# A change to a kernel

A Trainium2 kernel in raw Bass. Each change is traced through the code before it is run; then its result is given, and at the end why.

## The inputs

From the reference program:

~~~python
D_MODEL = 1024
BATCH = 1
SEQ = 512
DEPTH = 1
DEC_BATCH = 1
DEC_SEQ = 1024
PAST_LEN = 128
N_MEM = 256
GRID_W = 64
HEAD_DIM = 64
D_MIX = D_MODEL
D_SGU = D_MIX // 2
SGU_HEADS = D_SGU // HEAD_DIM
D_NA = D_MIX - D_SGU
NA_HEADS = D_NA // HEAD_DIM
D_IN = 2 * D_SGU + 3 * D_NA
CHUNK = 128
NA_KH_MAX = 8
NA_KW = 16
NA_QCOLS = 16
NA_KCOLS = 2 * NA_KW
N_COL_BLOCKS = GRID_W // NA_QCOLS
XA_HEADS = 4
XA_HEAD_DIM = 128
D_XA = XA_HEADS * XA_HEAD_DIM
N_GROUPS = 4
EXPERTS_PER_GROUP = 8
N_EXPERTS = N_GROUPS * EXPERTS_PER_GROUP
TOP_K_IN_GROUP = 2
D_EXPERT = 128
EPS = 1e-6
kernel_name = 'hymba_gmlp_natten_hmoe_encoder'
_drawn_inputs = setup_inputs
def setup_inputs(seed: int = 0) -> dict:
    key = jax.random.key(seed)
    ks = jax.random.split(key, 32)
    nrm = lambda k, shape, s: jax.random.normal(k, shape, jnp.float32) * s
    gain = lambda k, shape: 1.0 + 0.02 * jax.random.normal(k, shape, jnp.float32)
    L = DEPTH
    return {
        'x_prompt': nrm(ks[0], (BATCH, SEQ, D_MODEL), 1.0),
        'x_sample': nrm(ks[1], (DEC_BATCH, DEC_SEQ, D_MODEL), 1.0),
        'mem_prompt': nrm(ks[2], (BATCH, N_MEM, D_MODEL), 1.0),
        'mem_sample': nrm(ks[3], (DEC_BATCH, N_MEM, D_MODEL), 1.0),
        'g_mix': gain(ks[4], (L, D_MODEL)),
        'w_in': nrm(ks[5], (L, D_MODEL, D_IN), D_MODEL ** -0.5),
        'g_sgu_v': gain(ks[6], (L, D_SGU)),
        'sgu_w': nrm(ks[7], (L, SGU_HEADS, CHUNK, CHUNK), CHUNK ** -0.5),
        'sgu_b': 1.0 + nrm(ks[8], (L, SGU_HEADS, CHUNK), 0.02),
        'na_rpb': nrm(ks[9], (L, NA_HEADS, 2 * NA_KH_MAX - 1, 2 * NA_KW - 1), 0.1),
        'g_out_a': gain(ks[10], (L, D_SGU)),
        'g_out_b': gain(ks[11], (L, D_NA)),
        'w_out': nrm(ks[12], (L, D_MIX, D_MODEL), D_MIX ** -0.5),
        'g_xattn': gain(ks[13], (L, D_MODEL)),
        'g_mem': gain(ks[14], (L, D_MODEL)),
        'w_xq': nrm(ks[15], (L, D_MODEL, D_XA), D_MODEL ** -0.5),
        'w_xkv': nrm(ks[16], (L, D_MODEL, 2 * D_XA), D_MODEL ** -0.5),
        'w_xo': nrm(ks[17], (L, D_XA, D_MODEL), D_XA ** -0.5),
        'g_moe': gain(ks[18], (L, D_MODEL)),
        'w_router_group': nrm(ks[19], (L, D_MODEL, N_GROUPS), D_MODEL ** -0.5),
        'w_router_expert': nrm(ks[20], (L, D_MODEL, N_EXPERTS), D_MODEL ** -0.5),
        'w_exp_gate': nrm(ks[21], (L, N_EXPERTS, D_MODEL, D_EXPERT), D_MODEL ** -0.5),
        'w_exp_up': nrm(ks[22], (L, N_EXPERTS, D_MODEL, D_EXPERT), D_MODEL ** -0.5),
        'w_exp_down': nrm(ks[23], (L, N_EXPERTS, D_EXPERT, D_MODEL), D_EXPERT ** -0.5),
        'g_final': gain(ks[24], (D_MODEL,)),
    }
def setup_inputs(seed=0):
    import zlib
    import numpy as np
    out = dict(_drawn_inputs(seed))
    spreads = {}
    factors = {'g_sgu_v': 3.302,
     'sgu_b': 3.382,
     'g_out_a': 2.897,
     'g_out_b': 2.825,
     'g_xattn': 8.0,
     'g_mem': 5.429,
     'g_final': 8.114,
     'g_moe': 8.0}
    for name, (base, spread) in spreads.items():
        noise = np.random.default_rng([zlib.crc32(name.encode()), seed]).standard_normal(out[name].shape)
        drawn = base * np.exp(spread * noise) if base else spread * noise
        out[name] = __import__('jax').numpy.asarray(drawn.astype(out[name].dtype))
    for name, factor in factors.items():
        out[name] = (out[name] * factor).astype(out[name].dtype)
    return out
~~~

## The kernel

This version passes the check below. Parts that the changes do not touch are left out, as marked.

~~~python
import concourse.bass as bass
from concourse import mybir
from contextlib import ExitStack
F32 = mybir.dt.float32
F32R = mybir.dt.float32r
I32 = mybir.dt.int32
ALU = mybir.AluOpType
ACT = mybir.ActivationFunctionType
AX = mybir.AxisListType.X
P = 128
D = 1024
KT = D // P
SEQ_P, SEQ_S = 512, 1024
T = SEQ_P + SEQ_S
NT = T // P
CH = 512
NCH = T // CH
N_MEM = 256
HALF = 512
NH = 8
# ... lines 21 to 29 left out
XH = 4
NG, EPG = 4, 8
NE = NG * EPG
FE = 128
# ... lines 34 to 37 left out
NA_GROUPS = [((0, 1), 4, False), ((0, 1), 0, False),
# ... lines 39 to 44 left out
def hymba_encoder(nc, a, y_prompt, y_sample):
    ctx = ExitStack()
    with ctx:
# ... lines 48 to 52 left out
        def at(kb, *shape, dt=F32):
            used[0] += 1
            base = nc.sbuf_base + (-nc.sbuf_base) % 32
            return nc.alloc_sbuf_tensor_at(f"at_{kb}_{used[0]}".replace(".", "_"), [P, *shape], dt, offset=base + int(kb * 1024))[:]
        bank = [ctx.enter_context(nc.psum_tensor(f"bank{i}", [P, 512], F32)) for i in range(8)]
# ... lines 58 to 65 left out
        ident = at(192, P)
        small = at(192.5, 384)
        g_mix, g_xattn, g_mem, g_moe, g_out = (small[:, 8 * n:8 * n + 8] for n in range(5))
# ... lines 69 to 76 left out
        w_uvv = [at(16 * n, KT, HALF) for n in range(3)]
        xT = at(48, KT, T)
# ... lines 79 to 83 left out
        v_g, v_n, u_g, mixed, y_a = (at(168 + 2 * n, HALF) for n in range(5))
        y_an = [at(178 + 2 * j, HALF) for j in range(2)]
        v_st = [at(182 + 2 * j, HALF) for j in range(2)]
        sq_junk = at(186, HALF)
        x_junk0, x_junk = at(168, D), at(188, D)
        sgu_nat = at(188, NH, P)
        sgu_wT = at(194, NH, P)
        gv_row = at(198, HALF)
        na_bias = at(96, NPAIR, 3, KREL, KC)
        na_bias_row = at(114, NPAIR, 3, KREL, KC)
        w_qk = [at(132 + 4 * j, KT, P) for j in range(2)]
        w_qk_hi = [at(kb, KT, P, dt=F32R) for kb in (140, 194)]
        w_qk_lo = [at(132 + 4 * j, KT, P, dt=F32R) for j in range(2)]
        xT_hi = at(0, KT, T, dt=F32R)
        xT_lo = at(48, KT, T, dt=F32R)
        bias_src = at(200, 3, 15, KC)
        pad_t = at(206, 96)
        qk = at(144, NH, T)
        vals = at(0, NKG * 4, HALF)
# ... lines 103 to 107 left out
        w_out = [at(48 + 16 * n, KT, HALF) for n in range(2)]
        w_out_hi = [at(kb, KT, HALF, dt=F32R) for kb in (80, 128)]
        w_out_lo = [at(48 + 16 * n, KT, HALF, dt=F32R) for n in range(2)]
        y_cat = [at(96 + 4 * j, D) for j in range(2)]
        x_res = [at(104 + 4 * j, D) for j in range(2)]
        y_T = [at(112 + 4 * j, KT, P) for j in range(2)]
        y_hi = [at(176 + 4 * j, KT, P, dt=F32R) for j in range(2)]
        y_lo = [at(112 + 4 * j, KT, P, dt=F32R) for j in range(2)]
        yb_junk = at(198, HALF)
        mem_in = [at(120 + 4 * j, D) for j in range(2)]
        w_xkv = at(144, KT, D)
        mem_T = at(176, KT, 4 * P)
        k_mem = at(128, XH, 4 * P)
        v_mem = at(136, 4, HALF)
        hs = [at(194 + 4 * j, D) for j in range(2)]
        w_xq = at(80, KT, HALF)
        w_xo = at(144, XH, D)
        h_T = at(176, KT, CH)
        q_x = [at(160, XH, CH), at(96 + 24, XH, CH)]
        p_x = [at(72 + 2 * n, 2, N_MEM) for n in range(4)]
        pT_x = at(96, XH, 2, CH)
        o_T = at(112, XH, CH)
        r_T = [at(168 + 4 * j, KT, P) for j in range(2)]
        w_rt = at(202, KT, NG + NE)
# ... lines 132 to 151 left out
        before = at(182.5, P)
# ... lines 153 to 158 left out
        w_gu = [at(kb, 2, KT, FE) for kb in slots_kb]
        w_dn = [at(kb + 8, D) for kb in slots_kb]
        x_g = [at(144 + 4 * j, D) for j in range(2)]
        x_gT = [at(152 + 4 * j, KT, P) for j in range(2)]
# ... lines 163 to 170 left out
        w_in_here = [sem(f"w_in_here_{n}") for n in range(3)]
        consts_here = sem("consts_here")
        sgu_w_here = sem("sgu_w_here")
        x_here = pair("x_here")
        w_qk_here = pair("w_qk_here")
# ... lines 176 to 182 left out
        sgu_t, sgu_evac = sem("sgu_t"), sem("sgu_evac")
        v_done, u_done, v_gelu, u_gelu, v_sq, v_eps, v_rs, vn_ready, mix_done, mix_bias, ya_mul, ya_sq, ya_eps, ya_rs, yan_ready = (
            sem(n) for n in ("v_done", "u_done", "v_gelu", "u_gelu", "v_sq", "v_eps", "v_rs", "vn_ready", "mix_done",
                             "mix_bias", "ya_mul", "ya_sq", "ya_eps", "ya_rs", "yan_ready"))
        att_done, att_copied = sem("att_done"), sem("att_copied")
        qk_done, qk_evac_v, qk_evac_s = pair("qk_done"), pair("qk_evac_v"), pair("qk_evac_s")
# ... lines 189 to 196 left out
        yT_evac, wo_done, h_added = sem("yT_evac"), sem("wo_done"), pair("h_added")
# ... lines 198 to 203 left out
        route, route_exp, exp_done, chosen, route_const, count_done, slot_ready = (
            sem(n) for n in ("route", "route_exp", "exp_done", "chosen", "route_const", "count_done", "slot_ready"))
# ... lines 206 to 210 left out
            sem(n) for n in ("xgt_done", "xgt_evac", "gu_done", "e_silu", "e_act", "et_done", "et_evac", "y_done", "y_evac_s", "y_evac_v"))
        y_sent, all_sent, unused_filled = pair("y_sent"), sem("all_sent"), sem("unused_filled")
# ... lines 213 to 268 stand in the diff
            order.append(st)
            if st[0] == "S" and st[1] - 1 >= scaled:
                order += [("px", n) for n in range(scaled, st[1])]
                scaled = st[1]
        n_groups = {g: n for n, g in enumerate(groups)}
        n_norms = {g: n for n, g in enumerate(norms)}
# ... lines 275 to 288 left out
                    with eng.If(used > 4 * i + n):
                        body(NE + 4 * i + n, NE // 2 + 2 * i + n // 2, n, NE // RING + i)
# ... lines 291 to 303 stand in the diff
            return 3 + NT + NCH + NH + n
        def split_y(t):
            return 3 + NT + NCH + NH + 2 + t
        def make_hi(act, place, hi, x):
            nc.scalar.activation(hi, x, ACT.Copy).then_inc(hi_made, 1)
        def make_lo(dve, place, lo, x, hi):
            dve.wait_ge(hi_made, place + 1)
            nc.vector.tensor_tensor(lo, x, hi.bitcast(F32), ALU.subtract).then_inc(lo_made, 1)
        def split_products(out, terms):
            for k, (w_hi, w_lo, x_hi, x_lo) in enumerate(terms):
# ... lines 314 to 321 left out
        def tiles(eng, body, pairs=NT // 2):
# ... lines 323 to 338 left out
        def _(sp):
# ... lines 340 to 347 stand in the diff
            sp.dma_start(g_out[:, 0:4], column("g_out_a"), allow_slow_non_contiguous=True).then_inc(consts_here, 16)
# ... lines 349 to 355 stand in the diff
            sp.wait_ge(fill_made, 1)
# ... lines 357 to 363 left out
            for qc in range(QC):
                dst = bias_src[qc:P:QC]
                for kind in range(3):
                    start = (47, 39, 31)[kind] - qc
                    if kind == 0 and qc < 8:
                        d, s = dst[:, 0, :, 0:QC], rpb[:, :, 15 - qc:31 - qc]
                    elif kind == 2 and qc > 8:
                        d, s = dst[:, 2, :, QC:KC], rpb[:, :, 15 - qc:31 - qc]
                    else:
                        d, s = dst[:, kind], pad[:, :, start:start + KC]
# ... lines 374 to 376 left out
            def channel_tiles(i):
                for j in range(2):
                    sp.wait_ge(qk_done[j], i)
                    sp.dma_start(w_qk[j], w_in[:, :, bass.ds(2 * HALF + (2 * i + j) * P, P)]).then_inc(w_qk_here[j], 16)
# ... lines 381 to 386 left out
            sp.wait_ge(att_done, NT)
# ... lines 388 to 400 left out
            for j in range(2):
                sp.wait_ge(v_stored[j], 16 * NT // 2)
                sp.wait_ge(qk_done[j], NH // 2)
# ... lines 404 to 410 left out
            def head_pair(hp):
                for g in range(NKG):
                    sp.wait_ge(o_evac, 4 * (NKG * hp + g + 1))
                    for half in range(2):
                        dst = y_mix[g * GTOK:(g + 1) * GTOK, bass.ds(HALF + (2 * hp + half) * HD, HD)]
                        sp.dma_start(dst.rearrange("(n q) d -> q n d", n=4),
                                     na_o[g % 2][half * HD:(half + 1) * HD]).then_inc(na_stored[g % 2], 16)
# ... lines 418 to 440 left out
            sp.wait_ge(wo_done, NT)
# ... lines 442 to 445 left out
            def load_expert(e, n, used):
                if used is not None:
                    sp.wait_ge(y_done, used)
                one = slice(e, e + 1) if isinstance(e, int) else bass.ds(e, 1)
                sp.dma_start(w_gu[n][:, 0], a["w_exp_gate"][0, one].rearrange("e (k p) f -> p (e k) f", p=P)).then_inc(w_e_here[n], 16)
                sp.dma_start(w_gu[n][:, 1], a["w_exp_up"][0, one].rearrange("e (k p) f -> p (e k) f", p=P)).then_inc(w_e_here[n], 16)
                sp.dma_start(w_dn[n], a["w_exp_down"][0, one].rearrange("e p d -> (e p) d")).then_inc(w_e_here[n], 16)
            sp.wait_ge(mm_done, 2 * XH)
            sp.dma_start(w_xo, a["w_xo"][0].rearrange("(k p) n -> p k n", p=P)).then_inc(w_xo_here, 16)
            for e in (0, 1):
                load_expert(e, e, None)
            first_moe = n_norms["moe", 0]
            for n in range(first_moe, len(norms)):
                t = norms[n][1]
                sp.wait_ge(n_ready, n + 1)
                sp.dma_start(xn_moe[t * P:(t + 1) * P], hs[n % 2]).then_inc(xn_stored[n % 2], 16)
                if t == TPC - 1:
                    sp.wait_ge(mm_done, n_groups["q", NCH - 1, XH - 1] + 1)
                    load_expert(3, 3, None)
            sp.wait_ge(mm_done, len(groups))
            for e in (2, 4, 5, 6, 7):
                load_expert(e, e, None)
            with sp.Fori(0, NE // RING - 1) as r:
                for n in range(RING):
                    load_expert(RING * (r + 1) + n, n, RING * r + n + 1)
            sp.wait_ge(table_ready, 1)
            def load_overflow(b, half, n, r):
                e = sp.value_load(over_e[0:1, bass.ds(b - NE, 1)], min_val=0, max_val=NE - 1)
                load_expert(e, n, b - 3)
            overflow_blocks(sp, load_overflow)
            sp.dma_start(gf_row, a["g_final"].partition_broadcast(P)).then_inc(consts_here, 16)
# ... lines 477 to 487 left out
        def _(pool):
# ... lines 489 to 493 left out
            pool.memset(ident, 0.0).then_inc(ident_made, 1)
            pool.wait_ge(ident_made, 1)
            pool.affine_select(out=ident, in_=ident, compare_op=ALU.not_equal, fill=1.0, base=0,
# ... lines 497 to 528 left out
            pool.wait_ge(att_done, NT)
            pool.memset(na_bias_row, -MASKED).then_inc(bias_neg, 1)
            for j in range(2):
                pool.wait_ge(qk_done[j], NH // 2)
# ... lines 533 to 538 left out
            def head_pair(hp):
                for g in range(NKG):
                    pool.wait_ge(s_done, 2 * (NSTEP * hp + max(2 * g - 2, 0)))
                    for half in range(2):
                        rows = slice(half * HD, (half + 1) * HD)
                        q = qk[rows, hp, g * GTOK:(g + 1) * GTOK].rearrange("p (r n c) -> p n r c", n=4, c=QC)
                        pool.tensor_copy(q_diag[g % 2][rows, :, half], q).then_inc(diag_ready, 1)
# ... lines 546 to 552 left out
            pool.wait_ge(mm_done, n_groups["q", NCH - 1, XH - 1] + 1)
# ... lines 554 to 597 left out
            for t in range(NT):
                if t + 1 < NT:
                    gather_y(t + 1)
                n = len(norms) + t
                rsqrt(4 + n % 2, n_sq, n + 1, n_eps, n + 1, n_rs)
        @blk.scalar
# ... lines 604 to 610 stand in the diff
                nc.scalar.activation(x_junk0 if first else x_junk, x_in[j], ACT.Square,
                                     scale=D ** -0.5, accum_out=ms[:, j:j + 1]).then_inc(x_sq[j], 1)
            def split_w_in(n):
                act.wait_ge(w_in_here[n], 16)
                make_hi(act, W_UVV_PLACE[n], w_uvv_hi[n], w_uvv[n])
# ... lines 616 to 623 stand in the diff
            split_w_in(0)
            split_w_in(2)
            def tile_work(i, j, last):
                t = 2 * i + j
                nxt = (i, 1) if j == 0 else (i + 1, 0)
                if not last:
                    square_x(*nxt)
# ... lines 631 to 635 left out
                nc.scalar.activation(sq_junk, v_g, ACT.Square, scale=HALF ** -0.5,
# ... lines 637 to 640 left out
                if not last:
                    split_x_tile(*nxt)
                act.wait_ge(att_done, t + 1)
                act.wait_ge(v_stored[j], 16 * i)
# ... lines 645 to 650 stand in the diff
                                     accum_out=ms[:, 3:4]).then_inc(ya_sq, 1)
                act.wait_ge(yan_ready, t + 1)
                for r in range(2):
# ... lines 654 to 673 stand in the diff
                    nc.scalar.activation(qk[:, 2 * i + j, CH:2 * CH], bank[3 * j + 1][:], ACT.Copy).then_inc(qk_evac_s[j], 1)
                    if not last:
                        split_w(i + 1, j)
# ... lines 677 to 701 left out
            make_hi(act, split_w_out(0), w_out_hi[0], w_out[0])
            with act.Fori(1, NPAIR) as hp:
                head_pair(hp)
            def square_y(i, j):
                act.wait_ge(y_here[j], 16 * (i + 1))
                act.wait_ge(x_sq[1 - j], NT // 2 + i + j)
                nc.scalar.activation(yb_junk, y_cat[j][:, HALF:], ACT.Square, scale=HALF ** -0.5,
                                     accum_out=ms[:, j:j + 1]).then_inc(x_sq[j], 1)
            def split_y_tile(i, j):
                t = 2 * i + j
                act.wait_ge(yT_evac, 2 * (t + 1))
                make_hi(act, split_y(t), y_hi[j], y_T[j])
# ... lines 714 to 716 left out
            make_hi(act, split_w_out(1), w_out_hi[1], w_out[1])
# ... lines 718 to 724 left out
            def source(n):
                kind, t = norms[n]
                return mem_in[n % 2] if kind == "mem" else H[:, t]
            def wait_source(eng, n):
                kind, t = norms[n]
                if kind == "mem":
                    eng.wait_ge(mem_here[n % 2], 16 * (n // 2 + 1))
                elif kind == "h":
                    eng.wait_ge(h_added[t % 2], 2 * (t // 2 + 1))
                else:
# ... lines 735 to 741 stand in the diff
                    stored = (n - n_norms["moe", 0]) // 2
                    if stored > 0:
# ... lines 744 to 746 left out
                elif what == "S":
# ... lines 748 to 755 left out
                elif what == "PT":
                    c, t, hp = n // 8, (n % 8) // 2, n % 2
                    act.wait_ge(ptx_done, n + 1)
                    if n % 8 == 0 and c > 0:
                        act.wait_ge(mm_done, n_groups["o", c - 1, XH - 1] + 1)
# ... lines 761 to 766 left out
            def expert(b, half, n, r):
# ... lines 768 to 770 left out
                act.wait_ge(y_sent[n % 2], 16 * half)
                nc.scalar.activation(y_st[n % 2][:, 0:HALF], bank[5][:], ACT.Copy).then_inc(y_evac_s, 1)
# ... lines 773 to 783 left out
            for t in range(NT):
# ... lines 785 to 787 left out
                n = len(norms) + t
                nc.scalar.activation(out_st[t % 2], H[:, t], ACT.Square, scale=D ** -0.5,
                                     accum_out=ms[:, 4 + n % 2:5 + n % 2]).then_inc(n_sq, 1)
        @blk.vector
        def _(dve):
# ... lines 793 to 802 stand in the diff
            def evac_xT(i, j):
                dve.wait_ge(xt_done[j], i + 1)
                t = 2 * i + j
                for n in range(2):
# ... lines 807 to 819 stand in the diff
                t = 2 * i + j
                nxt = (i, 1) if j == 0 else (i + 1, 0)
                if not last:
                    scale_x(*nxt)
                dve.wait_ge(v_rs, t + 1)
                dve.wait_ge(mix_done, t)
# ... lines 826 to 831 stand in the diff
                                        sgu_b.unsqueeze(2).to_broadcast([P, NH, HD]), ALU.add).then_inc(mix_bias, 1)
# ... lines 833 to 836 left out
                dve.wait_ge(ya_rs, t + 1)
# ... lines 838 to 854 stand in the diff
                    for n in (0, 2):
                        nc.vector.tensor_copy(qk[:, 2 * i + j, n * CH:(n + 1) * CH], bank[3 * j + n][:]).then_inc(qk_evac_v[j], 1)
                    if not last:
                        split_w(i + 1, j)
# ... lines 859 to 863 left out
            def head_pair(hp):
                base = NSTEP * hp
                def scores(s):
                    keys, first, row_masked = NA_GROUPS[s // 2]
                    width = len(keys) * P
                    kind = s % 2
                    bias = (na_bias_row if row_masked else na_bias)[:, hp, kind:kind + 2, first:first + width // KC]
# ... lines 871 to 888 left out
                def evac_o(s):
# ... lines 890 to 894 left out
                    for half in range(2):
                        rows = slice(half * HD, (half + 1) * HD)
                        o = bank[6 + s % 2][rows, 0:2 * P].rearrange("p (n d) -> p n d", n=2)[:, :, half * HD:(half + 1) * HD]
# ... lines 898 to 907 left out
            make_lo(dve, split_w_out(0), w_out_lo[0], w_out[0], w_out_hi[0])
            with dve.Fori(1, NPAIR) as hp:
                head_pair(hp)
            def scale_y(i, j):
                dve.wait_ge(x_rs[j], NT // 2 + i + 1)
                nc.vector.tensor_scalar(y_cat[j][:, HALF:], y_cat[j][:, HALF:], rs[:, j:j + 1], None, ALU.mult).then_inc(yb_ready[j], 1)
            def gain_evac(dst, n, gain, done):
                g = gain[:, 4 * n:4 * n + 4].unsqueeze(2).to_broadcast([P, 4, P])
# ... lines 916 to 922 stand in the diff
                make_lo(dve, split_y(2 * i + j), y_lo[j], y_T[j], y_hi[j])
# ... lines 924 to 926 left out
            make_lo(dve, split_w_out(1), w_out_lo[1], w_out[1], w_out_hi[1])
            split_y_tile(0, 0)
            def add_rows(i, j, last, last_pair):
                if not last:
                    nxt = (i, 1) if j == 0 else (i + 1, 0)
                    evac_yT(*nxt)
                    split_y_tile(*nxt)
# ... lines 934 to 936 left out
                dve.wait_ge(wo_done, t + 1)
                dve.wait_ge(xr_here[j], 32 * (i + 1))
                for n in range(2):
                    cols = slice(n * HALF, (n + 1) * HALF)
                    nc.vector.tensor_tensor(H[:, t, cols], bank[2 + 2 * j + n][:], x_res[j][:, cols], ALU.add).then_inc(h_added[j], 1)
            out_tiles(dve, add_rows)
            for what, n in order:
                if what == "pre":
                    dve.wait_ge(n_rs, n + 1)
                    src = mem_in[n % 2] if norms[n][0] == "mem" else H[:, norms[n][1]]
                    nc.vector.tensor_scalar(hs[n % 2], src, rs[:, 4 + n % 2:5 + n % 2], None, ALU.mult).then_inc(n_ready, 1)
                elif what == "T":
                    kind, t = norms[n]
                    dve.wait_ge(nt_done, n + 1)
                    if kind == "mem":
                        dst, gain = mem_T[:, :, t * P:(t + 1) * P], g_mem
                    elif kind == "h":
                        if t % TPC == 0 and t > 0:
                            dve.wait_ge(mm_done, n_groups["q", t // TPC - 1, XH - 1] + 1)
                        dst, gain = h_T[:, :, (t % TPC) * P:(t % TPC + 1) * P], g_xattn
                    else:
                        if t >= 2:
                            dve.wait_ge(mm_done, n_groups["route", t - 2] + 1)
# ... lines 960 to 962 left out
                elif what == "mm":
# ... lines 964 to 966 left out
                    if kind == "xo":
                        t, half = which
# ... lines 969 to 992 left out
            def step(ins):
                done[0] += 1
                ins.then_inc(route, 1)
                dve.wait_ge(route, done[0])
# ... lines 997 to 1005 left out
            dve.wait_ge(mm_evac, len(groups))
            dve.wait_ge(mm_done, len(groups))
# ... lines 1008 to 1073 left out
            def expert(b, half, n, r):
# ... lines 1075 to 1080 left out
                dve.wait_ge(y_sent[n % 2], 16 * half)
                nc.vector.tensor_copy(y_st[n % 2][:, HALF:], bank[6][:]).then_inc(y_evac_v, 1)
# ... lines 1083 to 1085 left out
            dve.wait_ge(consts_here, 16 * 9)
# ... lines 1087 to 1093 left out
            for t in range(NT):
                if t + 1 < NT:
                    add_experts(t + 1)
                dve.wait_ge(n_rs, len(norms) + t + 1)
                n = len(norms) + t
                nc.vector.scalar_tensor_tensor(out_st[t % 2], H[:, t], rs[:, 4 + n % 2:5 + n % 2], gf_row, ALU.mult, ALU.mult).then_inc(f_out, 1)
        @blk.tensor
        def _(pe):
            def transposes(banks, src, blocks, done, waits=()):
                for s, w in waits:
                    pe.wait_ge(s, w)
                for k in range(blocks):
# ... lines 1106 to 1117 stand in the diff
                for k in range(KT):
                    last = nc.tensor.transpose(bank[k // 4][:, (k % 4) * P:(k % 4 + 1) * P], x_in[j][:, k * P:(k + 1) * P], ident)
                last.then_inc(xt_done[j], 1)
            def project(i, j, out, n, done):
# ... lines 1122 to 1127 stand in the diff
                pe.wait_ge(lo_made, split_x(t) + 1)
                pe.wait_ge(v_gelu, t)
                project(i, j, bank[2], 1, v_done)
                if first:
# ... lines 1132 to 1136 left out
                elif not last:
                    transpose_x(i + 1, 0)
                if first:
                    pe.wait_ge(lo_made, W_UVV_PLACE[2] + 1)
# ... lines 1141 to 1146 stand in the diff
                                          start=True, stop=True)
                mm.then_inc(mix_done, 1)
            tiles(pe, tile_work)
            pe.wait_ge(mix_bias, NT)
            pe.wait_ge(att_copied, NT)
            def channel_tiles(i):
                for j in range(2):
                    pe.wait_ge(lo_made, split_w_qk(i, j) + 1)
                    pe.wait_ge(qk_evac_v[j], 2 * i)
# ... lines 1156 to 1162 stand in the diff
                    last.then_inc(qk_done[j], 1)
            first_then_loop(pe, NH // 2, channel_tiles)
# ... lines 1165 to 1167 left out
            def head_pair(hp):
# ... lines 1169 to 1182 left out
                def transpose_p(s):
# ... lines 1184 to 1187 left out
                    for n in range(2):
                        for k in range(nk):
                            last = nc.tensor.transpose(bank[4 + n][:, k * P:(k + 1) * P], na_p[s % 2][:, n, k * P:(k + 1) * P], ident)
# ... lines 1191 to 1221 left out
            def out_tile(i, j, last):
# ... lines 1223 to 1229 left out
                for n in range(2):
                    mm = split_products(bank[2 + 2 * j + n][:], [(y_hi[j][:, k], y_lo[j][:, k], w_out_hi[n][:, k], w_out_lo[n][:, k])
                                                                 for k in range(KT)])
                mm.then_inc(wo_done, 1)
# ... lines 1234 to 1236 left out
            for what, n in stages:
# ... lines 1238 to 1243 left out
                elif what == "mm":
# ... lines 1245 to 1256 left out
                    elif kind == "q":
                        c, h = which
                        pe.wait_ge(w_xq_here, 16)
                        pe.wait_ge(nt_evac, 2 * (n_norms["h", TPC * c + TPC - 1] + 1))
# ... lines 1261 to 1266 left out
                    elif kind == "xo":
                        t, half = which
                        pe.wait_ge(w_xo_here, 16)
                        pe.wait_ge(mm_evac, n_groups["o", t // TPC, XH - 1] + 1)
                        q = t % TPC
                        steps = [(o_T[:, h, q * P:(q + 1) * P], w_xo[:, h, half * HALF:(half + 1) * HALF]) for h in range(XH)]
                    else:
                        t = which[0]
                        pe.wait_ge(w_rt_here, 32)
                        pe.wait_ge(nt_evac, 2 * (n_norms["moe", t] + 1))
                        b = b[:, 0:NG + NE]
                        steps = [(r_T[t % 2][:, k], w_rt[:, k]) for k in range(KT)]
                    for k, (w, x) in enumerate(steps):
                        mm = nc.tensor.matmul(b if kind == "route" else b[:], w, x, start=(k == 0), stop=(k == len(steps) - 1))
                    mm.then_inc(mm_done, 1)
                elif what == "S":
                    c, t, hp = n // 8, (n % 8) // 2, n % 2
                    seq = 0 if c * CH < SEQ_P else 1
                    pe.wait_ge(mm_evac, n_groups["q", c, XH - 1] + 1)
                    if n >= 2:
                        pe.wait_ge(px_exp, 2 * (n - 1))
                    for h in (2 * hp, 2 * hp + 1):
                        mm = nc.tensor.matmul(bank[6 + n % 2][:, (h % 2) * N_MEM:(h % 2 + 1) * N_MEM],
                                              q_x[c % 2][:, h, t * P:(t + 1) * P], k_mem[:, h, seq * N_MEM:(seq + 1) * N_MEM],
                                              start=True, stop=True)
                    mm.then_inc(sx_done, 1)
# ... lines 1293 to 1303 left out
            pe.wait_ge(ptx_evac, 8 * NCH)
# ... lines 1305 to 1308 left out
            nc.tensor.transpose(bank[2][:, 0:NBLK], slot_rows_f[0:NBLK], ident[0:NBLK, 0:NBLK]).then_inc(rows_T, 1)
            pe.wait_ge(table_ready, 1)
            def transpose_xg(b, half, n):
                pe.wait_ge(xg_here[n % 2], 16 * (half + 1))
# ... lines 1313 to 1316 left out
            def expert(b, half, n, r):
                pe.wait_ge(xgt_evac, 2 * (b + 1))
                pe.wait_ge(w_e_here[n], 48 * (r + 1))
                for k in range(KT):
                    mm = nc.tensor.matmul(bank[2][:, 0:2 * FE], x_gT[n % 2][:, k], w_gu[n][:, :, k], start=(k == 0), stop=(k == KT - 1))
                mm.then_inc(gu_done, 1)
                transpose_xg(b + 1, half + n % 2, n + 1)
                pe.wait_ge(e_act, b + 1)
                nc.tensor.transpose(bank[4][:, 0:P], act_e[n % 2], ident).then_inc(et_done, 1)
# ... lines 1326 to 1328 left out
                for k in range(2):
                    mm = nc.tensor.matmul(bank[5 + k][:], act_T[n % 2], w_dn[n][:, k * HALF:(k + 1) * HALF], start=True, stop=True)
                mm.then_inc(y_done, 1)
# ... lines 1332 to 1352 left out
~~~

## The check

Each version is built for the chip and then run in the instruction-level simulator with its race detector on. The run must end, and the outputs must be finite and agree with the reference within bounds. A version can fail by a data race, a semaphore race, a deadlock, NaN or inf, wrong values, a read of memory that it has not written, or a refusal by the build. The simulator fills memory that was never written with NaN and refuses most reads of bytes that still belong to an earlier tile.

## Change 1, to the kernel above

~~~diff
--- before.py
+++ after.py
@@ -213,56 +213,88 @@
         f_add, f_out = sem("f_add"), sem("f_out")
         yg_here, out_sent = pair("yg_here"), pair("out_sent")
         TPC = CH // P
-        norms = [("mem", n) for n in range(4)] + [("h", t) for t in range(TPC)]
-        norms += [("h", TPC + t) for t in range(TPC)]
-        norms += [("h", 2 * TPC + t) for t in range(TPC)]
-        norms += [("moe", t) for t in range(TPC)]
-        norms += [("moe", TPC + t) for t in range(TPC)] + [("moe", 2 * TPC + t) for t in range(TPC)]
-        groups = [("k_mem", h) for h in range(XH)] + [("v_mem", n) for n in range(4)]
-        groups += [("q", 0, h) for h in range(XH)]
+        norms = [("mem", n) for n in range(4)] + [("h", t) for t in range(NT)] + [("moe", t) for t in range(NT)]
+        groups = []
         stages = []
-        stages += [("T", n) for n in range(4)] + [("mm", g) for g in range(8)] + [("T", n) for n in range(4, 8)]
-        stages += [("mm", g) for g in range(8, 12)]
+        def mm(*group):
+            stages.append(("mm", len(groups)))
+            groups.append(group)
+        def T_of(*norm):
+            stages.append(("T", norms.index(norm)))
+        def interleave(*lists):
+            longest = max(len(calls) for calls in lists)
+            for n in range(longest):
+                for calls in lists:
+                    for m in range(n * len(calls) // longest, (n + 1) * len(calls) // longest):
+                        calls[m][0](*calls[m][1:])
+        def routing_of(tiles):
+            calls = [(T_of, "moe", tiles[0])]
+            for t, nxt in zip(tiles, tiles[1:]):
+                calls += [(mm, "route", t), (T_of, "moe", nxt)]
+            return calls + [(mm, "route", tiles[-1])]
+        def S(n):
+            stages.append(("S", n))
+        def PT(n):
+            stages.append(("PT", n))
+        for n in range(4):
+            T_of("mem", n)
+        interleave([(mm, "k_mem", h) for h in range(XH)] + [(mm, "v_mem", n) for n in range(4)],
+                   [(T_of, "h", n) for n in range(TPC)])
+        for h in range(XH):
+            mm("q", 0, h)
+        interleave([(S, n) for n in range(4)], [(T_of, "h", TPC + n) for n in range(TPC)])
         for c in range(NCH):
-            nxt = []
+            if c > 0:
+                for n in range(4):
+                    S(8 * c + n)
+            softmax = []
+            for n in range(8):
+                softmax.append((PT, 8 * c + n))
+                if n < 4:
+                    softmax.append((S, 8 * c + 4 + n))
             if c + 1 < NCH:
-                stages += [("T", norms.index(("h", TPC * (c + 1) + n))) for n in range(TPC)]
-                nxt = [("q", c + 1, h) for h in range(XH)]
-            stages += [("S", 8 * c + s) for s in range(4)]
-            for s in range(8):
-                if s < len(nxt):
-                    stages.append(("mm", len(groups)))
-                    groups.append(nxt[s])
-                stages.append(("PT", 8 * c + s))
-                if s < 4:
-                    stages.append(("S", 8 * c + 4 + s))
+                interleave(softmax, [(mm, "q", c + 1, h) for h in range(XH)])
+            else:
+                interleave(softmax, routing_of(range(TPC, 2 * TPC)))
             for h in range(XH):
-                stages.append(("mm", len(groups)))
-                groups.append(("o", c, h))
-            if c > 0:
-                for n in range(TPC):
-                    stages.append(("T", norms.index(("moe", TPC * (c - 1) + n))))
-                    stages.append(("mm", len(groups)))
-                    groups.append(("route", TPC * (c - 1) + n))
-            for t in range(TPC):
-                for half in range(2):
-                    stages.append(("mm", len(groups)))
-                    groups.append(("xo", TPC * c + t, half))
-        for n in range(TPC):
-            stages.append(("T", norms.index(("moe", 2 * TPC + n))))
-            stages.append(("mm", len(groups)))
-            groups.append(("route", 2 * TPC + n))
+                mm("o", c, h)
+            xo = [(mm, "xo", TPC * c + t, half) for t in range(TPC) for half in range(2)]
+            if c == 0:
+                interleave(xo, [(T_of, "h", 2 * TPC + n) for n in range(TPC)])
+            elif c + 1 < NCH:
+                interleave(xo, routing_of(range(TPC)))
+            else:
+                for call in xo[:3]:
+                    call[0](*call[1:])
+                last = 2 * TPC
+                T_of("moe", last)
+                for n, call in enumerate(xo[3:]):
+                    call[0](*call[1:])
+                    if n == 1:
+                        mm("route", last)
+                        T_of("moe", last + 1)
+                    elif n == 3:
+                        mm("route", last + 1)
+                        T_of("moe", last + 2)
+                mm("route", last + 2)
+                T_of("moe", last + 3)
+                mm("route", last + 3)
         place = {st: n for n, st in enumerate(stages)}
+        sq_at, pre_at = {0: 0, 1: 0}, {0: 0}
+        for n in range(2, len(norms)):
+            sq_at[n] = place["T", n - 2] + 1
+        for n in range(1, len(norms)):
+            pre_at[n] = place["T", n - 1]
+        for n, (kind, t) in enumerate(norms):
+            if kind == "moe":
+                after = place["mm", groups.index(("xo", t, 1))] + 1
+                sq_at[n] = max(sq_at[n], after)
+                pre_at[n] = max(pre_at[n], min(after + 1, place["T", n]))
         order = []
-        ahead = {}
-        for n in range(1, len(norms)):
-            ahead[n] = place["T", n - 1]
-            if norms[n][0] == "moe":
-                ahead[n] = max(ahead[n], place["mm", groups.index(("xo", norms[n][1], 1))] + 1)
-        order.append(("pre", 0))
         scaled = 0
         for k, st in enumerate(stages):
-            order += [("pre", n) for n in range(1, len(norms)) if ahead[n] == k]
+            order += [("sq", n) for n in range(len(norms)) if sq_at[n] == k]
+            order += [("pre", n) for n in range(len(norms)) if pre_at[n] == k]
             if st[0] == "PT":
                 order += [("px", n) for n in range(scaled, st[1] + 1)]
                 scaled = max(scaled, st[1] + 1)
@@ -291,13 +323,15 @@
         NSTEP = 2 * NKG
         def na_steps():
             return [(2 * g + n, g, (2 * n, 2 * n + 1)) for g in range(NKG) for n in range(2)]
+        def is_first(i, j):
+            return isinstance(i, int) and i == 0 and j == 0
         W_UVV_PLACE = {1: 0, 0: 2, 2: 3}
         def split_x(t):
             return 1 if isinstance(t, int) and t == 0 else 3 + t
         def split_xT(n):
             return 3 + NT + (0 if n == 0 else n + 1)
         def split_w_qk(i, j):
-            if isinstance(i, int) and i == 0 and j == 0:
+            if is_first(i, j):
                 return split_xT(0) + 1
             return 3 + NT + NCH + 2 * i + j
         def split_w_out(n):
@@ -340,8 +374,9 @@
             w_in = a["w_in"][0].rearrange("(k p) n -> p k n", p=P)
             def column(name):
                 return a[name][0].rearrange("(k p) -> p k", p=P)
+            sp.dma_start(g_mix, column("g_mix"), allow_slow_non_contiguous=True).then_inc(consts_here, 16)
+            sp.dma_start(w_uvv[1], w_in[:, :, HALF:2 * HALF]).then_inc(w_in_here[1], 16)
             sp.dma_start(sgu_nat, a["sgu_w"][0].rearrange("h p q -> p h q")).then_inc(sgu_w_here, 16)
-            sp.dma_start(g_mix, column("g_mix"), allow_slow_non_contiguous=True).then_inc(consts_here, 16)
             sp.dma_start(g_xattn, column("g_xattn"), allow_slow_non_contiguous=True).then_inc(consts_here, 16)
             sp.dma_start(g_mem, column("g_mem"), allow_slow_non_contiguous=True).then_inc(consts_here, 16)
             sp.dma_start(g_moe, column("g_moe"), allow_slow_non_contiguous=True).then_inc(consts_here, 16)
@@ -349,7 +384,6 @@
             sp.dma_start(g_out[:, 4:8], column("g_out_b"), allow_slow_non_contiguous=True).then_inc(consts_here, 16)
             sp.dma_start(sgu_b, a["sgu_b"][0].rearrange("h p -> p h"), allow_slow_non_contiguous=True).then_inc(consts_here, 16)
             sp.dma_start(gv_row, a["g_sgu_v"][0].partition_broadcast(P)).then_inc(consts_here, 16)
-            sp.dma_start(w_uvv[1], w_in[:, :, HALF:2 * HALF]).then_inc(w_in_here[1], 16)
             sp.dma_start(w_uvv[0], w_in[:, :, 0:HALF]).then_inc(w_in_here[0], 16)
             sp.dma_start(w_uvv[2], w_in[:, :, 4 * HALF:5 * HALF]).then_inc(w_in_here[2], 16)
             rpb = a["na_rpb"][0]
@@ -604,7 +638,7 @@
         def _(act):
             def square_x(i, j):
                 act.wait_ge(x_here[j], 16 * (i + 1))
-                first = isinstance(i, int) and i == 0 and j == 0
+                first = is_first(i, j)
                 if not first:
                     act.wait_ge(sgu_t, 2)
                     act.wait_ge(x_sq[1 - j], i + j)
@@ -616,8 +650,13 @@
             def split_x_tile(i, j):
                 t = 2 * i + j
                 act.wait_ge(xf_evac, 2 * (t + 1))
-                act.wait_ge(att_done, 2 * i)
+                if not is_first(i, j):
+                    act.wait_ge(att_done, t - 1)
                 make_hi(act, split_x(t), x_hi[j], xT[:, :, bass.ds(t * P, P)])
+            def split_w(i, j):
+                act.wait_ge(w_qk_here[j], 16 * (i + 1))
+                act.wait_ge(qk_done[j], i)
+                make_hi(act, split_w_qk(i, j), w_qk_hi[j], w_qk[j])
             square_x(0, 0)
             split_w_in(1)
             split_x_tile(0, 0)
@@ -645,6 +684,9 @@
                 nc.scalar.activation(v_st[j], bank[4][:], ACT.Copy).then_inc(att_copied, 1)
                 act.wait_ge(att_copied, t + 1)
                 act.dma_start(v_att[bass.ds(t * P, P)], v_st[j]).then_inc(v_stored[j], 16)
+                if last:
+                    make_hi(act, split_xT(0), xT_hi[:, :, 0:CH], xT[:, :, 0:CH])
+                    split_w(0, 0)
                 act.wait_ge(ya_mul, t + 1)
                 act.wait_ge(v_sq, t + 1)
                 nc.scalar.activation(sq_junk, y_a, ACT.Square, scale=HALF ** -0.5,
@@ -654,20 +696,13 @@
                     dst = y_mix[bass.ds(i * GTOK, GTOK), 0:HALF].rearrange("(n r c) d -> n r c d", n=4, r=QROWS)
                     act.dma_start(dst[:, 2 * j + r], y_an[j][r * GW:(r + 1) * GW]).then_inc(ya_stored[j], 16)
             tiles(act, tile_work)
+            act.wait_ge(mix_done, NT)
+            for n in range(1, NCH):
+                make_hi(act, split_xT(n), xT_hi[:, :, n * CH:(n + 1) * CH], xT[:, :, n * CH:(n + 1) * CH])
+            split_w(0, 1)
             for j in range(2):
                 act.wait_ge(ya_stored[j], 16 * 2 * NT // 2)
                 act.wait_ge(v_stored[j], 16 * NT // 2)
-            def split_w(i, j):
-                act.wait_ge(w_qk_here[j], 16 * (i + 1))
-                act.wait_ge(qk_done[j], i)
-                make_hi(act, split_w_qk(i, j), w_qk_hi[j], w_qk[j])
-            act.wait_ge(att_done, NT)
-            act.wait_ge(mix_done, NT)
-            for n in range(NCH):
-                make_hi(act, split_xT(n), xT_hi[:, :, n * CH:(n + 1) * CH], xT[:, :, n * CH:(n + 1) * CH])
-                if n == 0:
-                    split_w(0, 0)
-            split_w(0, 1)
             def channel_tiles(i, last=False):
                 for j in range(2):
                     act.wait_ge(qk_done[j], i + 1)
@@ -735,7 +770,7 @@
                     eng.wait_ge(mm_evac, n_groups["xo", t, 1] + 1)
             act.wait_ge(x_sq[1], NT)
             for what, n in order:
-                if what == "pre":
+                if what == "sq":
                     wait_source(act, n)
                     if n >= 2:
                         act.wait_ge(nt_done, n - 1)
@@ -793,10 +828,6 @@
             nc.vector.memset(pad_t, MASKED).then_inc(fill_made, 1)
             nc.vector.memset(bias_src, MASKED).then_inc(fill_made, 1)
             nc.vector.memset(zeros, 0.0).then_inc(fill_made, 1)
-            for n in range(2):
-                dve.wait_ge(sgu_t, n + 1)
-                nc.vector.tensor_copy(sgu_wT[:, 4 * n:4 * n + 4], bank[n][:].rearrange("p (h q) -> p h q", h=4)).then_inc(sgu_evac, 1)
-            dve.wait_ge(consts_here, 16 * 8)
             def scale_x(i, j):
                 dve.wait_ge(x_rs[j], i + 1)
                 nc.vector.tensor_scalar(x_in[j], x_in[j], rs[:, j:j + 1], None, ALU.mult).then_inc(xs_ready[j], 1)
@@ -807,13 +838,23 @@
                     g = g_mix[:, 4 * n:4 * n + 4].unsqueeze(2).to_broadcast([P, 4, P])
                     nc.vector.tensor_tensor(xT[:, 4 * n:4 * n + 4, bass.ds(t * P, P)], bank[n][:].rearrange("p (k t) -> p k t", k=4), g,
                                             ALU.mult).then_inc(xf_evac, 1)
-                dve.wait_ge(att_done, 2 * i)
+                if not is_first(i, j):
+                    dve.wait_ge(att_done, t - 1)
                 make_lo(dve, split_x(t), x_lo[j], xT[:, :, bass.ds(t * P, P)], x_hi[j])
             def split_w_in(n):
                 make_lo(dve, W_UVV_PLACE[n], w_uvv_lo[n], w_uvv[n], w_uvv_hi[n])
+            def split_w(i, j):
+                make_lo(dve, split_w_qk(i, j), w_qk_lo[j], w_qk[j], w_qk_hi[j])
+            def split_chunk(n):
+                c = slice(n * CH, (n + 1) * CH)
+                make_lo(dve, split_xT(n), xT_lo[:, :, c], xT[:, :, c], xT_hi[:, :, c])
             scale_x(0, 0)
             split_w_in(1)
+            dve.wait_ge(consts_here, 16 * 8)
             evac_xT(0, 0)
+            for n in range(2):
+                dve.wait_ge(sgu_t, n + 1)
+                nc.vector.tensor_copy(sgu_wT[:, 4 * n:4 * n + 4], bank[6 + n][:].rearrange("p (h q) -> p h q", h=4)).then_inc(sgu_evac, 1)
             split_w_in(0)
             split_w_in(2)
             def tile_work(i, j, last):
@@ -826,6 +867,9 @@
                 nc.vector.scalar_tensor_tensor(v_n, v_g, rs[:, 2:3], gv_row, ALU.mult, ALU.mult).then_inc(vn_ready, 1)
                 if not last:
                     evac_xT(*nxt)
+                else:
+                    split_chunk(0)
+                    split_w(0, 0)
                 dve.wait_ge(mix_done, t + 1)
                 dve.wait_ge(ya_mul, t)
                 nc.vector.tensor_tensor(mixed.rearrange("p (h d) -> p h d", h=NH), bank[5][:].rearrange("p (h d) -> p h d", h=NH),
@@ -838,17 +882,12 @@
                 dve.wait_ge(ya_stored[j], 32 * i)
                 nc.vector.tensor_scalar(y_an[j], y_a, rs[:, 3:4], None, ALU.mult).then_inc(yan_ready, 1)
             tiles(dve, tile_work)
+            for n in range(1, NCH):
+                split_chunk(n)
+            split_w(0, 1)
             for j in range(2):
                 dve.wait_ge(ya_stored[j], 16 * 2 * NT // 2)
                 dve.wait_ge(v_stored[j], 16 * NT // 2)
-            def split_w(i, j):
-                make_lo(dve, split_w_qk(i, j), w_qk_lo[j], w_qk[j], w_qk_hi[j])
-            for n in range(NCH):
-                c = slice(n * CH, (n + 1) * CH)
-                make_lo(dve, split_xT(n), xT_lo[:, :, c], xT[:, :, c], xT_hi[:, :, c])
-                if n == 0:
-                    split_w(0, 0)
-            split_w(0, 1)
             def channel_tiles(i, last=False):
                 for j in range(2):
                     dve.wait_ge(qk_done[j], i + 1)
@@ -916,7 +955,8 @@
                 nc.vector.tensor_tensor(dst, bank[n][:].rearrange("p (k t) -> p k t", k=4), g, ALU.mult).then_inc(done, 1)
             def evac_yT(i, j):
                 dve.wait_ge(yt_done[j], i + 1)
-                dve.wait_ge(wo_done, 2 * i)
+                if not is_first(i, j):
+                    dve.wait_ge(wo_done, 2 * i + j - 1)
                 for n in range(2):
                     gain_evac(y_T[j][:, 4 * n:4 * n + 4], n, g_out, yT_evac)
             def split_y_tile(i, j):
@@ -1106,12 +1146,6 @@
                     last = nc.tensor.transpose(banks[k // 4][:, (k % 4) * P:(k % 4 + 1) * P], src(k), ident)
                 last.then_inc(done, 1)
             pe.wait_ge(ident_made, 2)
-            pe.wait_ge(sgu_w_here, 16)
-            for n in range(2):
-                for h in range(4 * n, 4 * n + 4):
-                    last = nc.tensor.transpose(bank[n][:, (h % 4) * P:(h % 4 + 1) * P], sgu_nat[:, h], ident)
-                last.then_inc(sgu_t, 1)
-            pe.wait_ge(sgu_evac, 2)
             def transpose_x(i, j):
                 pe.wait_ge(xs_ready[j], i + 1)
                 pe.wait_ge(xf_evac, 2 * (2 * i + j))
@@ -1122,6 +1156,11 @@
                 split_products(out[:], [(x_hi[j][:, k], x_lo[j][:, k], w_uvv_hi[n][:, k], w_uvv_lo[n][:, k])
                                         for k in range(KT)]).then_inc(done, 1)
             transpose_x(0, 0)
+            pe.wait_ge(sgu_w_here, 16)
+            for n in range(2):
+                for h in range(4 * n, 4 * n + 4):
+                    last = nc.tensor.transpose(bank[6 + n][:, (h % 4) * P:(h % 4 + 1) * P], sgu_nat[:, h], ident)
+                last.then_inc(sgu_t, 1)
             def tile_work(i, j, last):
                 t = 2 * i + j
                 first = isinstance(t, int) and t == 0
@@ -1141,6 +1180,8 @@
                 pe.wait_ge(att_copied, t)
                 project(i, j, bank[4], 2, att_done)
                 pe.wait_ge(vn_ready, t + 1)
+                if first:
+                    pe.wait_ge(sgu_evac, 2)
                 pe.wait_ge(mix_bias, t)
                 for h in range(NH):
                     mm = nc.tensor.matmul(bank[5][:, h * HD:(h + 1) * HD], sgu_wT[:, h], v_n[:, h * HD:(h + 1) * HD],
@@ -1156,7 +1197,7 @@
                     pe.wait_ge(qk_evac_s[j], i)
                     for n in range(NCH):
                         c = slice(n * CH, (n + 1) * CH)
-                        if isinstance(i, int) and i == 0 and j == 0:
+                        if is_first(i, j):
                             pe.wait_ge(lo_made, split_xT(n) + 1)
                         last = split_products(bank[3 * j + n][:], [(w_qk_hi[j][:, k], w_qk_lo[j][:, k], xT_hi[:, k, c], xT_lo[:, k, c])
                                                                    for k in range(KT)])
~~~

### Trace

1. Hunks in order.
- H1: `norms` keeps the order mem 0-3, h 4-15, moe 16-27. `stages` is interleaved anew. `order` gains "sq" at `sq_at` and keeps "pre" at `pre_at`.
- H2: helper `is_first`.
- H3, H4: SP issues `g_mix` and `w_uvv[1]` first.
- H5, H6: ACT `split_x_tile` waits `att_done >= t-1` instead of `2*i`. `split_w` is defined earlier.
- H7: on the last tile ACT writes `xT_hi[:, :, 0:CH]` and `w_qk_hi[0]`.
- H8: the remaining splits move above the `ya_stored`/`v_stored` waits. The `att_done >= NT` wait is removed.
- H9: ACT squares at "sq".
- H10, H11: the DVE `sgu_wT` evacuation reads banks 6, 7 after `evac_xT(0,0)`. The `consts_here` wait moves. `att_done >= t-1`.
- H12, H13: DVE `make_lo` mirror of H7, H8.
- H14: `evac_yT` waits `wo_done >= t-1`.
- H15-H17: PE sgu transposes go to banks 6, 7. The `sgu_evac` wait moves before the first mix matmul.
- H18: `is_first`.

2. H3, H4, H10. `consts_here` still gets eight increments before the wait of 128. `scale_x` and `split_w_in` read no constant, and `evac_xT(0,0)` reads `g_mix` after the moved wait. Closed by `dve.wait_ge(consts_here, 16 * 8)`.

3. H6, H11. `x_hi[j]` was last read by tile t-2's projections, the last of which raises `att_done` to t-1. For j=1, t-1 = 2i, unchanged. For j=0, 2i-1 is exactly tile 2i-2 done. For t=1 the wait is 0. In a `Fori` (i >= 1) the value is at least 1. H14 has the same arithmetic for `y_T[j]` and `wo_done`.

4. H15-H17. In this phase PE writes banks 6, 7 only for the sgu transposes; DVE reads each after `sgu_t >= n+1`. `sgu_wT` is read after `sgu_evac >= 2`. `x_junk` at 188 KiB aliases `sgu_nat` and keeps `act.wait_ge(sgu_t, 2)`. The removed `sgu_evac` wait protected banks 0, 1, which now only hold x transposes. Cycle? DVE: `evac_xT(0,0)`, then waits `sgu_t`. PE needs only `sgu_w_here` for that. `split_w_in(0)` follows. No cycle.

5. H7, places. Last tile t=11 has no `split_x_tile(nxt)`. The final x split is place 3+11=14. `split_xT(0)`=15, `split_w_qk(0,0)`=16, `split_xT(1)`=17, `split_xT(2)`=18, `split_w_qk(0,1)`=3+12+3+1=19. Both engines issue in this order.

6. H7, aliasing of `xT_hi` at 0-48 KiB with `w_uvv` and probably its splits. ACT has passed `att_done >= t+1 = 12` just above, so all projections are complete; v and u precede the att projection on PE, and the Trainium skill (TensorE: Matmul & The Clock Gate) states that matmuls end in program order. `xT_lo` overwrites `xT` chunk 0 (tiles 0-3) after `hi_made >= 16`, long after their x splits.

7. H7, `split_w(0,0)` writes `w_qk_hi[0]` at 140-144 KiB, now before `mix_done >= NT`. What the last tile still uses: `v_g`..`y_a` 168-178, `y_an` 178-182, `v_st` 182-186, `sq_junk` 186-188, columns of `small` from 192.5, `sgu_wT` 194-198, `gv_row` 198-200. None overlaps 140. `w_qk_hi[1]` at 194 aliases `sgu_wT` and stays behind `act.wait_ge(mix_done, NT)`. The addresses of `x_in`, `x_hi`, `w_uvv_hi`, `w_uvv_lo` are left out; their readers are done by `att_done`=12. `w_qk[0]` is loaded in SP's `channel_tiles`; the lines before it (381 is after, 374-376 before) are left out; the printed `sp.wait_ge(att_done, NT)` follows it.

8. H12, cycle? DVE at t=11 raises `vn_ready` first, then waits `hi_made >= 16, 17`. ACT reaches H7 after `att_done`=12 and `att_copied`, before waiting `ya_mul`. PE's att projection precedes its `vn_ready` wait. ACT's earlier `v_sq` work precedes. No cycle.

9. H8, H13. The splits now precede the store waits. They write 0-96, 132-144 and 194-198; the stores read 178-186. `qk` evacuation (144-192) still follows the waits.

10. H1, stage list, with k: T0-3 at 0-3. First interleave (8 and 4): index n odd emits one T, so k_mem0, k_mem1, T4, k_mem2, k_mem3, T5, v0, v1, T6, v2, v3, T7. Then q(0,0..3), S0, T8, S1, T9, S2, T10, S3, T11. c=0: softmax with q(1,h) every third call, o(0), xo with T12-15. c=1: S8-11, softmax with q(2), o(1), xo(4..7) with routing of 0-3. c=2: S16-19, softmax with routing 4-7, o(2), then xo 8,0; 8,1; 9,0; T24; 9,1; 10,0; route8; T25; 10,1; 11,0; route9; T26; 11,1; route10; T27; route11. T stages stay in ascending n, matching `nt_done >= n+1`.

11. Does `h_T` (176-192) overwrite `mem_T` (176-192) too early? T4 now comes after k_mem1, while k_mem2, k_mem3 and v_mem0-3 are still to run. The DVE branch: `if t % TPC == 0 and t > 0: dve.wait_ge(mm_done, ...)`, then `dst = h_T[:, :, (t % TPC) * P:...]`. For t=0 there is no `mm_done` wait. Layout of both is [P, 8, 512]; T4 writes columns 0:128 of each k row, the same bytes as `mem_T[:, :, 0:128]`, mem tile 0.

12. Previously all eight mm groups preceded T4 on PE, so `nt_done >= 5` implied their completion. Now `nt_done >= 5` covers only k_mem0 and k_mem1. DVE then writes `h_T[:, :, 0:128]` gained by `g_xattn`. PE proceeds to k_mem2, which builds `k_mem[:, 2]` over all 4*P memory tokens. `mem_T` is the only transposed memory buffer printed; its read lines (1245-1256) are left out, but `k_mem` of shape [XH, 4P] and `v_mem` [4, HALF] are formed from it, v_mem0 from tile 0.

13. Is the write ordered against k_mem2's read? A wait `nt_evac >= 2*4` for the mem tiles is met before T4's evacuation. The bank-reuse wait on `mm_evac` refers to earlier groups. If groups rotate over two or more banks, k_mem2 needs only k_mem0's evacuation, which DVE issues before T4's. DVE's evacuation of T4 and PE's k_mem2 are then unordered: a write against a read of the same SBUF bytes. Lines 960-962 could hold a wait common to the T branch, but it would count T stages or earlier work, and a wait on all of v_mem there would block DVE before evacuating the groups that follow T4. Even where ordering happens by chance, later groups would read h data in place of memory data, giving wrong values, but the detector meets the unordered pair at k_mem2 first.

14. Remaining places. T12 waits q(1,3), which precedes it; T8 waits q(0,3). `r_T[t%2]` waits route t-2, always earlier. "sq" n+1 comes after T(n-1) with `nt_done >= n` waits; `ms` slot parity against "pre": sq_at[n] follows pre(n-2)? pre_at[n-2]=place T(n-3), earlier for non-moe. For moe 24: sq after xo(8,1), pre one stage later, both before T24. For 27: xo(11,1) precedes route10, sq at route10, pre at T27's place. No cycle seen.

15. Weighing. The first phase closes on printed waits. The cross-attention phase has DVE writing `h_T[:, :, 0:128]` at T4 with no wait on the k_mem2..v_mem3 matmuls that still read the aliased `mem_T`. The forecast is a data race, with wrong values as the lesser alternative.

Verdict before the run: it fails with a data race (chance of passing: 5 in 100).

### Result

The version read memory that it had not written, or went out of bounds.

~~~text
RuntimeError: Attempt to read data for sbuf tensor at_176_77_125 (id: 82) accessed memory that's potentially conflicting with
  - at_176_84_132 (line 56, 
~~~

## Trying a fix

Steps 11 to 13 found this fault. `at_176_77_125` is `mem_T` and `at_176_84_132` is `h_T`, seven `at` calls later, both at 176 KiB. The message is cut after "line 56". Stage order can supply the cure: a DVE wait for later groups could block their evacuation.

~~~diff
--- before.py
+++ after.py
@@ -239,6 +239,7 @@
         for n in range(4):
             T_of("mem", n)
-        interleave([(mm, "k_mem", h) for h in range(XH)] + [(mm, "v_mem", n) for n in range(4)],
-                   [(T_of, "h", n) for n in range(TPC)])
+        for h in range(XH):
+            mm("k_mem", h)
+        interleave([(mm, "v_mem", n) for n in range(4)], [(T_of, "h", n) for n in range(TPC)])
         for h in range(XH):
             mm("q", 0, h)
~~~

All `k_mem` groups now precede T4, and `v_mem` n precedes T4+n, so `nt_done` covers the last read of each column tile. Group numbers stay unchanged. This rests on `v_mem` n reading only token tile n, in a left-out line. Strided partial reuse already passes with `xT` and `xT_lo`. A fault hidden in the later interleaving remains the main risk; a pass is likelier than not. Chance of passing: 80 in 100.

The patched version passed the check.

The pass confirms that the new order removes the refused read; it ran in the simulator, not on a chip. The patch cures the fault by ordering. It gives up placing T4 and T5 before `v_mem` 0 and puts one T after each `v_mem` group. That `v_mem` n reads only token tile n was a guess at a left-out line; the pass fits it.

## Why change 1 failed

The check refuses a read of bytes that still belong to an earlier tile, here bytes of `mem_T` that had been written under the name `h_T`. The message does not name the stage that wrote them; T4 is the first that does. Before the change, all eight groups preceded T4 on PE, so `dve.wait_ge(nt_done, n + 1)` covered their reads.

A chip would be harmed (not run): any k_mem or v_mem group that reads those bytes after the write would form keys or values from h data.

The trace in hindsight. Steps 10 to 12 hold on recount. Step 13 went wrong in naming the failure: "the detector meets the unordered pair at k_mem2 first". That assumed a bank rotation that is left out, and assumed that a race report comes before the refusal of the read. The same step lists "wrong values" as the other outcome, and step 15 repeats both the data race and the wrong values. Neither applies the printed rule of the check. `mem_T` and `h_T` are separate `at(176, ...)` allocations, so once T4's write lands, a read of those bytes under the name `mem_T` is refused, ordered or not. Six groups follow T4, so such a read was to be expected, and wrong values could not have come first. The trace named no second fault, and the patched version, which changes only the stage order, showed none.

To carry over. When stages are interleaved anew, list the tensors whose bytes overlap, at the same offset or not, and check that the last read of the old name still precedes the first write of the new one on the same bytes, and that a wait or an explicit drain orders the two. Where the write lands before a read of the old name, expect this check to refuse the read rather than to show wrong values; where no wait orders the two, a race report is possible too.
